# A change to a kernel

A Trainium2 kernel in Tile. Each change is traced through the code before it is run; then its result is given, and at the end why.

## The inputs

From the reference program:

~~~python
D_MODEL = 1024
BATCH = 1
SEQ = 1024
DEPTH = 1
CHUNK = 64
D_MIX = D_MODEL
D_HGRN = D_MIX // 2
D_CONV = D_MIX - D_HGRN
HGRN_HEAD_DIM = 128
HGRN_HEADS = D_HGRN // HGRN_HEAD_DIM
CONV_WIDTH = 3
CONV_GROUPS = 8
EPS = 1e-6
IN_COLS = 4 * D_HGRN + 4 * D_CONV
kernel_name = "hgrn2_shortconv_parallel_hybrid"
_drawn_inputs = setup_inputs
def setup_inputs(seed: int = 0) -> dict:
    key = jax.random.key(seed)
    ks = jax.random.split(key, 9)
    f32 = jnp.float32
    x = jax.random.normal(ks[0], (BATCH, SEQ, D_MODEL), f32)
    norm_gain = 1.0 + 0.02 * jax.random.normal(ks[1], (DEPTH, D_MODEL), f32)
    w_in = jax.random.normal(ks[2], (DEPTH, D_MODEL, IN_COLS), f32) * D_MODEL ** -0.5
    lb_logits = 1.0 + 0.1 * jax.random.normal(ks[3], (DEPTH + 1, D_HGRN), f32)
    conv_w = jax.random.normal(ks[4], (DEPTH, CONV_WIDTH, D_CONV), f32) * CONV_WIDTH ** -0.5
    hgrn_norm_gain = 1.0 + 0.02 * jax.random.normal(ks[5], (DEPTH, D_HGRN), f32)
    conv_norm_gain = 1.0 + 0.02 * jax.random.normal(ks[6], (DEPTH, D_CONV), f32)
    w_out = jax.random.normal(ks[7], (DEPTH, D_MIX, D_MODEL), f32) * D_MIX ** -0.5
    final_norm_gain = 1.0 + 0.02 * jax.random.normal(ks[8], (D_MODEL,), f32)
    return {"x": x, "norm_gain": norm_gain, "w_in": w_in, "lb_logits": lb_logits,
            "conv_w": conv_w, "hgrn_norm_gain": hgrn_norm_gain,
            "conv_norm_gain": conv_norm_gain, "w_out": w_out,
            "final_norm_gain": final_norm_gain}
def setup_inputs(seed=0):
    import zlib
    import numpy as np
    out = dict(_drawn_inputs(seed))
    spreads = {}
    factors = {}
    for name, (base, spread) in spreads.items():
        noise = np.random.default_rng([zlib.crc32(name.encode()), seed]).standard_normal(out[name].shape)
        drawn = base * np.exp(spread * noise) if base else spread * noise
        out[name] = __import__('jax').numpy.asarray(drawn.astype(out[name].dtype))
    for name, factor in factors.items():
        out[name] = (out[name] * factor).astype(out[name].dtype)
    return out
~~~

## The kernel

This version passes the check below.

~~~python
import heapq
from contextlib import ExitStack
import concourse.bass as bass
import concourse.tile as tile
from concourse import mybir
from concourse.masks import make_identity
from concourse._compat import with_exitstack
F32 = mybir.dt.float32
F32R = mybir.dt.float32r
I32 = mybir.dt.int32
AF = mybir.ActivationFunctionType
ALU = mybir.AluOpType
PSUM = bass.MemoryType.PSUM
P = 128
D = 1024
S = 1024
NK = D // P
NT = S // P
W = 512
NH = 4
CH = 64
EPS = 1e-6
NWARM = 8
STEP = 18
NLAG = 40
AHEAD = 200
TLAG = 6
C_NG, C_HLB, C_CW, C_CG, C_HG = 0, 8, 16, 28, 32
NCOL = 36
A11, A12, A22, S1, S2, S3, S4 = range(7)
OPERAND = {"M1": (A11, "B11"), "M2": (A12, "B21"), "M3": (S4, "B22"), "M4": (A22, "T4"), "M5": (S1, "T1"),
           "M6": (S2, "T2"), "M7": (S3, "T3")}
ORDER = ["M1", "M5", "M2", "M6", "M3", "M4", "M7"]
ORDER0 = ["M1", "M2", "M5", "M4", "M6", "M3", "M7"]
class Stream:
    def __init__(self, nc):
        self.T, self.n, self.heap, self.seq = nc.tensor, 0, [], 0
    def mm(self, *args, **kw):
        self.T.matmul(*args, **kw)
        self.n += 1
        if self.heap and self.heap[0][0] <= self.n:
            heapq.heappop(self.heap)[2]()
    def later(self, delay, fn):
        heapq.heappush(self.heap, (self.n + delay, self.seq, fn))
        self.seq += 1
    def flush(self):
        while self.heap:
            heapq.heappop(self.heap)[2]()
@with_exitstack
def hybrid_block(ctx: ExitStack, tc: tile.TileContext, xT, x, wv, wpair, wout, cols, fgain, out):
    nc = tc.nc
    A, V, G, T = nc.scalar, nc.vector, nc.gpsimd, nc.tensor
    const = ctx.enter_context(tc.tile_pool(name="const", bufs=1))
    hip = ctx.enter_context(tc.tile_pool(name="hip", bufs=5))
    lop = ctx.enter_context(tc.tile_pool(name="lop", bufs=5))
    rawp = ctx.enter_context(tc.tile_pool(name="rawp", bufs=4))
    tpool = ctx.enter_context(tc.tile_pool(name="tpool", bufs=3))
    tmp = ctx.enter_context(tc.tile_pool(name="tmp", bufs=8))
    qk = ctx.enter_context(tc.tile_pool(name="qk", bufs=2))
    sm = ctx.enter_context(tc.tile_pool(name="sm", bufs=2))
    dram = ctx.enter_context(tc.tile_pool(name="dram", bufs=2, space=bass.MemoryType.DRAM))
    psa = ctx.enter_context(tc.tile_pool(name="psa", bufs=1, space=PSUM))
    psb = ctx.enter_context(tc.tile_pool(name="psb", bufs=4, space=PSUM))
    ctx.enter_context(tc.manual_schedule(engines={mybir.EngineType.PE, mybir.EngineType.SP}))
    pe = Stream(nc)
    BUFS = {"tmp": 8, "keep": 4, "cn": 3}
    def t512(name, tag="tmp"):
        return tmp.tile([P, W], F32, tag=tag, name=name, bufs=BUFS[tag])
    def bank_a(i, name):
        return psa.tile([P, W], F32, tag=f"ps{i}", name=name)
    def f32(ap):
        return ap.bitcast(F32)
    XH = const.tile([P, 7, 4, W], F32R, name="XH")
    XL = const.tile([P, 7, 4, W], F32R, name="XL")
    rst = const.tile([P, NT], F32, name="rst")
    vo = const.tile([P, NT, W], F32, name="vo")
    mb = const.tile([P, 4, S], F32, name="mb")
    col = const.tile([P, NCOL], F32, name="col")
    epsc = const.tile([P, 1], F32, name="epsc")
    ones = const.tile([P, 1], F32, name="ones")
    zeros = const.tile([P, 1], F32, name="zeros")
    ident = const.tile([P, P], F32, name="ident")
    pa = [bank_a(t, f"pv{t}") for t in range(4)]
    V.memset(zeros, 0.0)
    V.memset(epsc, EPS)
    V.memset(ones, 1.0)
    for _ in range(NWARM):
        T.matmul(pa[3][:, :P], zeros.to_broadcast([P, P]), zeros.to_broadcast([P, P]), start=True, stop=True)
    make_identity(nc, ident)
    x0 = {}
    def x_at(hf, k):
        return x0[k] if hf == 0 else mb[:, k % 4, (k // 4) * W:(k // 4 + 1) * W]
    def v_parts(hf, k):
        b = ((S2, S1), (S3, S4))[hf][k // 4]
        return XH[:, b, k % 4, :], XL[:, b, k % 4, :]
    wvs = {}
    def split(hi, lo, src, eng=V):
        A.copy(hi, src)
        eng.tensor_tensor(lo, src, f32(hi), op=ALU.subtract)
    def load_wv(k):
        if k < 4:
            hi, lo = XH[:, A22, k, :], XL[:, A22, k, :]
        else:
            hi = hip.tile([P, W], F32R, tag="hi", name=f"wvh{k}")
            lo = lop.tile([P, W], F32R, tag="lo", name=f"wvl{k}")
        raw = rawp.tile([P, W], F32, tag="raw", name=f"wv{k}")
        nc.sync.dma_start(raw, wv[k])
        split(hi, lo, raw)
        wvs[k] = hi, lo
    sqacc = []
    V_ORDER = [range(NK), [4, 5, 6, 7, 0, 1, 2, 3]]
    def load_x(hf, k):
        if hf == 0:
            x0[k] = t512(f"x0_{k}")
        at = x_at(hf, k)
        hi, lo = v_parts(hf, k)
        g = col[:, C_NG + k:C_NG + k + 1]
        nc.sync.dma_start(at, xT[k, :, hf * W:(hf + 1) * W])
        if hf == 0 and k == 0:
            nc.sync.dma_start(col, cols)
        A.activation(hi, at, AF.Copy, scale=g)
        V.scalar_tensor_tensor(lo, at, g, f32(hi), op0=ALU.mult, op1=ALU.subtract)
        if hf == 1:
            i = V_ORDER[1].index(k)
            sq = t512(f"sx{k}", "cn" if i < 3 else "keep") if i < 7 else qk.tile([P, W], F32, tag="kh", name="sx")
            with tc.high_priority(AHEAD):
                A.activation(sq, at, AF.Square)
                if i == 0:
                    sqacc.append(sq)
                else:
                    G.tensor_tensor(sqacc[0], sqacc[0], sq, op=ALU.add)
    ssx = const.tile([P, 4], F32, name="ssx")
    def row_sum(t):
        xr = vo[:, 2 * t:2 * t + 2, :]
        nc.sync.dma_start(xr, x[t * P:(t + 1) * P, :].rearrange("p (a c) -> p a c", c=W))
        A.activation(xr, xr, AF.Square, accum_out=ssx[:, t:t + 1])
    def stats(hf):
        src = ssx
        if hf == 1:
            src = psb.tile([P, 4], F32, tag="ps", name="pst")
            for t in range(4):
                T.matmul(src[:, t:t + 1], sqacc[0][:, t * P:(t + 1) * P], ones, start=True, stop=True)
        r = rst[:, 4 * hf:4 * hf + 4]
        with tc.high_priority(AHEAD):
            A.activation(r, src, AF.Sqrt, bias=epsc, scale=1.0 / D)
            V.reciprocal(r, r)
    def normalise(hf):
        pr = psb.tile([P, W], F32, tag="ps", name=f"pr{hf}")
        for t in range(4):
            T.transpose(pr[:, t * P:(t + 1) * P], rst[:, 4 * hf + t:4 * hf + t + 1].to_broadcast([P, P]), ident)
        for k in (0, 4, 1, 5, 2, 6, 3, 7):
            at = x_at(hf, k)
            with tc.high_priority(AHEAD):
                V.scalar_tensor_tensor(at, at, col[:, C_NG + k:C_NG + k + 1], pr, op0=ALU.mult, op1=ALU.mult)
    def split_a(b, eng, ks=range(4)):
        for k in ks:
            at = x_at(*{A11: (0, k), A12: (0, k + 4), A22: (1, k + 4)}[b])
            split(XH[:, b, k, :], XL[:, b, k, :], at, eng)
    SUMS = {S3: ((0, 0), (0, 0), (1, 0), ALU.subtract), S1: ((1, 0), (1, 0), (1, 4), ALU.add),
            S2: ((1, 4), (1, 4), (0, 0), ALU.subtract), S4: ((0, 4), (0, 4), (1, 4), ALU.subtract)}
    def x_sum(which, k, eng):
        (h0, k0), (h1, k1), (h2, k2), op = SUMS[which]
        eng.tensor_tensor(x_at(h0, k + k0), x_at(h1, k + k1), x_at(h2, k + k2), op=op)
    def split_sum(which, k):
        h0, k0 = SUMS[which][0]
        split(XH[:, which, k, :], XL[:, which, k, :], x_at(h0, k + k0))
    def v_mms(hf, tiles, k):
        xh, xl = v_parts(hf, k)
        wh, wl = wvs[k]
        for t, p_ in enumerate(tiles):
            c = slice(t * P, (t + 1) * P)
            pe.mm(p_, xh[:, c], wh, start=(k == V_ORDER[hf][0]), stop=False)
            pe.mm(p_, xh[:, c], wl, start=False, stop=False)
            pe.mm(p_, xl[:, c], wh, start=False, stop=(k == V_ORDER[hf][-1]))
    def v_out(hf, tiles):
        for t, p_ in enumerate(tiles):
            with tc.high_priority(AHEAD):
                A.activation(vo[:, 4 * hf + t, :], p_, AF.Copy, scale=rst[:, 4 * hf + t:4 * hf + t + 1])
    pe.later(7 * 12 + 6, lambda: normalise(0))
    for k in range(NK):
        load_wv(k)
        load_x(0, k)
        if 2 <= k < 6:
            row_sum(k - 2)
        if k == NK - 1:
            stats(0)
        v_mms(0, pa, k)
    for k in V_ORDER[1]:
        load_x(1, k)
    pe.later(34, lambda: stats(1))
    pe.later(47, lambda: normalise(1))
    pb = [psb.tile([P, W], F32, tag="ps", name=f"pv{t}") for t in range(4, 7)]
    mask = const.tile([P, P], F32, name="mask")
    G.memset(mask, 1.0)
    G.affine_select(out=mask, in_=mask, pattern=[[1, P]], compare_op=ALU.is_ge, fill=0.0, base=0,
                    channel_multiplier=-1)
    bones = const.tile([P, 2], F32, name="bones")
    G.memset(bones, 0.0)
    G.memset(bones[0:64, 0:1], 1.0 / 64)
    G.memset(bones[64:128, 1:2], 1.0 / 64)
    NS = 3
    scbuf = [const.tile([P, P], F32, name=f"sc{i}") for i in range(NS)]
    for s_ in scbuf:
        G.memset(s_, 0.0)
    lbt = const.tile([P, 4, NH], F32, name="lbt")
    l0, l1 = col[:, C_HLB:C_HLB + NH], col[:, C_HLB + NH:C_HLB + 2 * NH]
    V.tensor_tensor(lbt[:, 0], l0, l1, op=ALU.max)
    V.tensor_tensor(lbt[:, 1], l0, lbt[:, 0], op=ALU.subtract)
    V.tensor_tensor(lbt[:, 2], l1, lbt[:, 0], op=ALU.subtract)
    ex = const.tile([P, 2, NH], F32, name="ex")
    A.activation(ex, lbt[:, 1:3], AF.Exp)
    V.tensor_tensor(lbt[:, 3], ex[:, 0], ex[:, 1], op=ALU.add)
    V.reciprocal(lbt[:, 3], lbt[:, 3])
    lb = const.tile([P, NH], F32, name="lb")
    V.tensor_tensor(lb, ex[:, 0], lbt[:, 3], op=ALU.mult)
    oml = const.tile([P, NH], F32, name="oml")
    V.tensor_scalar(oml, lb, -1.0, 1.0, op0=ALU.mult, op1=ALU.add)
    noml = const.tile([P, NH], F32, name="noml")
    V.tensor_scalar(noml, oml, -1.0, None, op0=ALU.mult)
    npair = wpair.shape[0]
    wops = {}
    def prep(n):
        b = {}
        for name, i in (("b11", 0), ("b12", 1), ("b21", 3), ("b22", 2)):
            b[name] = rawp.tile([P, W], F32, tag="raw", name=f"{name}_{n}")
            nc.sync.dma_start(b[name], wpair[n, i])
        ops = {}
        def part(name, src):
            hi = hip.tile([P, W], F32R, tag="hi", name=f"h{name}_{n}")
            lo = lop.tile([P, W], F32R, tag="lo", name=f"l{name}_{n}")
            split(hi, lo, src)
            ops[name] = hi, lo
        def diff(name, a, b_, eng):
            t = tpool.tile([P, W], F32, tag="t", name=f"{name}_{n}")
            eng.tensor_tensor(t, a, b_, op=ALU.subtract)
            return t
        t = {}
        def operand(name):
            if name not in t:
                t[name] = {
                    "T1": lambda: diff("t1", b["b12"], b["b11"], G),
                    "T2": lambda: diff("t2", b["b22"], operand("T1"), V),
                    "T3": lambda: diff("t3", b["b22"], b["b12"], V),
                    "T4": lambda: diff("t4", b["b21"], operand("T2"), G),
                }.get(name, lambda: b[name.lower()])()
            return t[name]
        for step in ORDER0 if n == 0 else ORDER:
            part(OPERAND[step][1], operand(OPERAND[step][1]))
        wops[n] = ops
    def product(ps, a, w, first):
        wh_, wl_ = w
        more = {} if first else {"skip_group_check": True}
        for k in range(4):
            c = slice(k * P, (k + 1) * P)
            pe.mm(ps, wh_[:, c], XH[:, a, k, :], start=(first and k == 0), stop=False, **more)
            pe.mm(ps, wh_[:, c], XL[:, a, k, :], start=False, stop=False, **more)
            pe.mm(ps, wl_[:, c], XH[:, a, k, :], start=False, stop=(k == 3), **more)
    free = [1, 2, 3, 0]
    def pair(n, c11, c12, c22, c21, mid=None):
        ops = wops.pop(n)
        ib, id_, ia, ie = free
        free[:] = [ia, id_, ie, ib]
        def keep(name, ps):
            t = t512(f"{name}_{n}", "keep")
            with tc.high_priority(AHEAD):
                A.copy(t, ps)
            return t
        banks = {key: bank_a(i, f"p{key}_{n}") for key, i in (("b", ib), ("d", id_), ("a", ia), ("e", ie))}
        kept = {}
        for i, step in enumerate(ORDER0 if n == 0 else ORDER):
            key, first, name = {"M1": ("b", True, "m1"), "M2": ("a", True, None), "M3": ("d", False, None),
                                "M4": ("e", True, "m4"), "M5": ("d", True, "m5"), "M6": ("b", False, "u2"),
                                "M7": ("b", False, None)}[step]
            ps = banks[key]
            product(ps, OPERAND[step][0], ops[OPERAND[step][1]], first)
            if name is not None:
                kept[name] = keep(name, ps)
            if step == "M2":
                c11(ps, kept["m1"])
            elif step == "M3":
                c12(ps, kept["u2"])
            elif step == "M7":
                c22(ps, kept["m5"])
                c21(ps, kept["m4"])
            if i == 2 and n + 1 < npair:
                prep(n + 1)
            if step == "M6" and mid is not None:
                mid()
    def add(out_, ps, t):
        V.tensor_tensor(out_, ps, t, op=ALU.add)
    def head(h, n):
        gates = [None, None]
        gts = sm.tile([P, NT, 2], F32, tag="gt", name=f"gt{h}")
        qhs = [qk.tile([P, W], F32, tag="qh", name=f"qh{h}_{hf}") for hf in range(2)]
        lbc, omc, nomc = lb[:, h:h + 1], oml[:, h:h + 1], noml[:, h:h + 1]
        def forget(hf):
            def on(ps, t):
                nm = f"{h}_{hf}"
                s_ = t512(f"f{nm}")
                add(s_, ps, t)
                A.activation(s_, s_, AF.Sigmoid)
                kh = qk.tile([P, W], F32, tag="kh", name=f"kh{nm}")
                A.activation(kh, s_, AF.Identity, scale=nomc, bias=omc)
                A.activation(s_, s_, AF.Identity, scale=omc, bias=lbc)
                e = t512(f"e{nm}")
                for c0 in range(0, W, CH):
                    V.tensor_tensor_scan(e[:, c0:c0 + CH], s_[:, c0:c0 + CH], zeros.to_broadcast([P, CH]), 1.0, op0=ALU.mult,
                                         op1=ALU.add)
                ei = t512(f"ei{nm}")
                for c0 in range(0, W, W // 4):
                    V.reciprocal(ei[:, c0:c0 + W // 4], e[:, c0:c0 + W // 4])
                ev = e.rearrange("p (a b c) -> p a b c", b=2, c=CH)
                eiv = ei.rearrange("p (a b c) -> p a b c", b=2, c=CH)
                gt = gts[:, 4 * hf:4 * hf + 4]
                A.copy(gt, ev[:, :, :, CH - 1])
                G.tensor_tensor(kh, kh, ei, op=ALU.mult)
                khv = kh.rearrange("p (a b c) -> p a b c", b=2, c=CH)
                G.tensor_tensor(khv[:, :, 0, :], khv[:, :, 0, :], gt[:, :, 0:1].to_broadcast([P, 4, CH]), op=ALU.mult)
                G.tensor_tensor(ev[:, :, 0, :], ev[:, :, 0, :], eiv[:, :, 0, CH - 1:CH].to_broadcast([P, 4, CH]),
                                op=ALU.mult)
                gates[hf] = kh, e
            return on
        def query(hf):
            def on(ps, t):
                add(qhs[hf], ps, t)
            return on
        pair(n, forget(0), query(0), query(1), forget(1))
        for hf in range(2):
            V.tensor_tensor(qhs[hf], qhs[hf], gates[hf][1], op=ALU.mult)
        gg = sm.tile([P, NT - 1], F32, tag="gg", name=f"gg{h}")
        V.tensor_tensor(gg, gts[:, 0:NT - 1, 1], gts[:, 1:NT, 0], op=ALU.mult)
        kts, states, decayed = {}, {}, {}
        def scores(pr):
            hf, a = divmod(pr, 4)
            n_ = f"{h}_{pr}"
            kp, qp = gates[hf][0][:, a * P:(a + 1) * P], qhs[hf][:, a * P:(a + 1) * P]
            psc = psb.tile([P, 2, P], F32, tag="ps", name=f"psc{n_}")
            T.matmul(psc[:, 0], kp, qp, start=True, stop=True)
            T.transpose(psc[:, 1], kp, ident)
            kts[pr] = sm.tile([P, P], F32, tag="kt", name=f"kt{n_}", bufs=3)
            with tc.high_priority(AHEAD):
                A.copy(kts[pr], psc[:, 1])
                V.copy_predicated(scbuf[(h * NT + pr) % NS], mask.bitcast(I32), psc[:, 0])
        def combine(pr):
            hf, a = divmod(pr, 4)
            n_ = f"{h}_{pr}"
            qp = qhs[hf][:, a * P:(a + 1) * P]
            vp = vo[:, pr, h * P:(h + 1) * P]
            sc, state = scbuf[(h * NT + pr) % NS], states.get(pr)
            po = psb.tile([P, 2, P], F32, tag="ps", name=f"po{n_}")
            if pr < NT - 1:
                T.matmul(po[:, 1], kts[pr], vp, start=True, stop=True)
            if state is not None:
                T.matmul(po[:, 0], qp, state, start=True, stop=False)
            T.matmul(po[:, 0], sc, vp, start=(state is None), stop=True)
            if pr < NT - 1:
                st = sm.tile([P, P], F32, tag="state", name=f"st{n_}")
                g = gg[:, pr:pr + 1]
                with tc.high_priority(AHEAD):
                    if state is None:
                        V.tensor_scalar(st, po[:, 1], g, None, op0=ALU.mult)
                    else:
                        V.scalar_tensor_tensor(st, po[:, 1], g, decayed[pr], op0=ALU.mult, op1=ALU.add)
                states[pr + 1] = st
                if pr < NT - 2:
                    decayed[pr + 1] = sm.tile([P, P], F32, tag="dec", name=f"dec{n_}")
                    A.activation(decayed[pr + 1], st, AF.Copy, scale=gg[:, pr + 1:pr + 2])
            A.copy(vp, po[:, 0])
            sq = sm.tile([P, P], F32, tag="sq", name=f"sq{n_}", bufs=1)
            A.activation(sq, po[:, 0], AF.Square, accum_out=ssa[:, h, pr:pr + 1])
            if pr < NT - 1:
                pe.later(STEP if pr else STEP + 8, lambda: combine(pr + 1))
                if pr < NT - 2:
                    pe.later(1, lambda: scores(pr + 2))
            else:
                head_norm(h)
        pe.later(20, lambda: scores(0))
        pe.later(30, lambda: scores(1))
        pe.later(50, lambda: combine(0))
    ssa = const.tile([P, NH, NT], F32, name="ssa")
    def head_norm(h):
        s = ssa[:, h, :]
        A.activation(s, s, AF.Sqrt, bias=epsc, scale=1.0 / P)
        V.reciprocal(s, s)
        for hf in range(2):
            ov = vo[:, 4 * hf:4 * hf + 4, h * P:(h + 1) * P]
            G.tensor_tensor(ov, ov, s[:, 4 * hf:4 * hf + 4].unsqueeze(2).to_broadcast([P, 4, P]), op=ALU.mult)
    def conv_y(j, hf):
        return mb[:, j, hf * W:(hf + 1) * W]
    def conv_in(j, n):
        cw = [col[:, C_CW + 3 * j + i:C_CW + 3 * j + i + 1] for i in range(3)]
        us = [t512(f"us{j}_{hf}") for hf in range(2)]
        def conv(hf):
            y, cu = conv_y(j, hf), us[hf]
            A.activation(y, cu, AF.Copy, scale=cw[2])
            for i in (1, 2):
                V.scalar_tensor_tensor(y[:, i:], cu[:, :W - i], cw[2 - i], y[:, i:], op0=ALU.mult, op1=ALU.add)
                if hf == 1:
                    V.scalar_tensor_tensor(y[:, :i], us[0][:, W - i:], cw[2 - i], y[:, :i], op0=ALU.mult, op1=ALU.add)
        c1 = t512(f"c{j}_1")
        def on_c0(ps, t):
            c0 = t512(f"c{j}_0")
            add(c0, ps, t)
            V.tensor_tensor(us[0], us[0], c0, op=ALU.mult)
            conv(0)
        def on_u1(ps, t):
            add(us[1], ps, t)
            V.tensor_tensor(us[1], us[1], c1, op=ALU.mult)
        pair(n, lambda ps, t: add(us[0], ps, t), on_c0, lambda ps, t: add(c1, ps, t), on_u1)
        conv(1)
    def conv_out(j, n):
        cg = col[:, C_CG + j:C_CG + j + 1]
        def norm(hf, sq):
            pss = psb.tile([P, 2, 4], F32, tag="ps", name=f"pss{j}_{hf}")
            for t in range(4):
                T.matmul(pss[:, :, t], sq[:, t * P:(t + 1) * P], bones, start=True, stop=True)
            r2 = sm.tile([P, 2, 4], F32, tag="r2", name=f"r2{j}_{hf}")
            A.activation(r2, pss, AF.Sqrt, bias=epsc, scale=1.0)
            V.reciprocal(r2, r2)
            rows = dram.tile([2, 4, P], F32, tag="rows", name=f"rows{j}_{hf}")
            nc.sync.dma_start(rows.rearrange("g t p -> p (g t)"), r2.rearrange("p g t -> p (g t)"))
            rs2 = t512(f"rs2{j}_{hf}", "cn")
            for g in range(2):
                nc.sync.dma_start(rs2[g * 64:(g + 1) * 64, :],
                                  rows[g].rearrange("t p -> (t p)").partition_broadcast(64))
            y = conv_y(j, hf)
            V.scalar_tensor_tensor(y, y, cg, rs2, op0=ALU.mult, op1=ALU.mult)
        def on_b(hf):
            def on(ps, t):
                nm = f"{j}_{hf}"
                y = conv_y(j, hf)
                b = t512(f"b{nm}", "cn")
                add(b, ps, t)
                V.tensor_tensor(y, y, b, op=ALU.mult)
                A.activation(b, y, AF.Square)
                pe.later(NLAG, lambda: norm(hf, b))
            return on
        def on_z(hf):
            def on(ps, t):
                nm = f"{j}_{hf}"
                y = conv_y(j, hf)
                z = t512(f"z{nm}")
                add(z, ps, t)
                sg = t512(f"sg{nm}")
                A.activation(sg, z, AF.Sigmoid)
                G.tensor_tensor(z, z, sg, op=ALU.mult)
                zs[hf] = z
                if hf == 0:
                    G.tensor_tensor(y, y, z, op=ALU.mult)
            return on
        zs = [None, None]
        def on_b1(ps, t):
            on_b(1)(ps, t)
            y = conv_y(j, 1)
            G.tensor_tensor(y, y, zs[1], op=ALU.mult)
        pair(n, on_b(0), on_z(0), on_z(1), on_b1)
    place = {4: (A11, 0), 5: (A11, 2), 6: (A12, 0), 7: (A12, 2), 0: (S2, 0), 1: (S2, 2), 2: (S1, 0), 3: (S1, 2)}
    def mixed(part, k, hf):
        b, u = place[k]
        return part[:, b, u + hf, :]
    def conv_split():
        for k in range(4, 8):
            for hf in range(2):
                hi = mixed(XH, k, hf)
                A.copy(hi, conv_y(k - 4, hf))
                V.tensor_tensor(mixed(XL, k, hf), conv_y(k - 4, hf), f32(hi), op=ALU.subtract)
    def gate_a(i, n, mid=None):
        todo = []
        def on(j, hf):
            def on_(ps, t):
                z = t512(f"za{j}_{hf}")
                sg = qk.tile([P, W], F32, tag="kh", name=f"sga{j}_{hf}")
                add(z, ps, t)
                A.activation(sg, z, AF.Sigmoid)
                G.tensor_tensor(z, z, sg, op=ALU.mult)
                def channels():
                    pt = psb.tile([P, W], F32, tag="ps", name=f"pt{j}_{hf}")
                    for t_ in range(4):
                        T.transpose(pt[:, t_ * P:(t_ + 1) * P], vo[:, 4 * hf + t_, j * P:(j + 1) * P], ident)
                    V.scalar_tensor_tensor(z, pt, col[:, C_HG + j:C_HG + j + 1], z, op0=ALU.mult, op1=ALU.mult)
                    todo.append((j, hf, z))
                pe.later(1, channels)
            return on_
        pair(n, on(2 * i, 0), on(2 * i + 1, 0), on(2 * i + 1, 1), on(2 * i, 1), mid)
        return todo
    def a_split(todo):
        for j, hf, z in todo:
            hi = mixed(XH, j, hf)
            A.copy(hi, z)
            V.tensor_tensor(mixed(XL, j, hf), z, f32(hi), op=ALU.subtract)
    p7 = bank_a(0, "pv7")
    v_out(0, pa)
    tiles = pb + [p7]
    for i, k in enumerate(V_ORDER[1]):
        v_mms(1, tiles, k)
        if i == 0:
            prep(0)
            split_a(A11, V)
        if i == 2:
            split_a(A12, G)
        if i == 3:
            for k_ in range(4):
                x_sum(S3, k_, V)
                x_sum(S1, k_, V)
                split_sum(S1, k_)
        if i >= 4:
            split_a(A22, G, [k])
    v_out(1, tiles)
    for k in range(4):
        x_sum(S2, k, V)
        split_sum(S2, k)
        x_sum(S4, k, G)
        split_sum(S4, k)
    for k in range(4):
        split_sum(S3, k)
    wo = {}
    OUT_ORDER = [4, 5, 6, 7, 0, 1, 2, 3]
    def load_out(n, k):
        i = OUT_ORDER.index(k)
        if n == 1:
            hi, lo = [part[:, (S3, A22)[i // 4], i % 4, :] for part in (XH, XL)]
        elif i >= 5:
            hi, lo = [part[:, S4, i - 5, :] for part in (XH, XL)]
        else:
            hi = hip.tile([P, W], F32R, tag="hi", name=f"woh{k}")
            lo = lop.tile([P, W], F32R, tag="lo", name=f"wol{k}")
        raw = rawp.tile([P, W], F32, tag="raw", name=f"wo{n}_{k}")
        nc.sync.dma_start(raw, wout[n, k])
        split(hi, lo, raw)
        wo[n, k] = hi, lo
    for h in range(NH):
        head(h, 3 * h)
        conv_in(h, 3 * h + 1)
        conv_out(h, 3 * h + 2)
    first = gate_a(0, 12)
    def mid():
        conv_split()
        a_split(first)
        for k in OUT_ORDER[:5]:
            load_out(0, k)
    second = gate_a(1, 13, mid)
    for k in OUT_ORDER[5:]:
        load_out(0, k)
    ssr = const.tile([P, 2, NT], F32, name="ssr")
    rf = const.tile([P, NT], F32, name="rf")
    groups = [[0, 1]] + [[t] for t in range(2, NT)]
    jobs = [(0, g) for g in groups] + [(1, [t]) for t in range(NT)]
    xres, r0, r1 = {}, {}, {}
    ssl = const.tile([P, 1], F32, name="ssl")
    def out_mms(ps, slots, n, ks, c0=0, c1=W):
        for k in ks:
            hi, lo = wo[n, k]
            wh, wl = hi[:, c0:c1], lo[:, c0:c1]
            for p_, t in zip(ps, slots):
                p_ = p_[:, c0:c1]
                c = slice(t % 4 * P, (t % 4 + 1) * P)
                xh, xl = mixed(XH, k, t // 4)[:, c], mixed(XL, k, t // 4)[:, c]
                pe.mm(p_, xh, wh, start=(k == OUT_ORDER[0]), stop=False)
                pe.mm(p_, xh, wl, start=False, stop=False)
                pe.mm(p_, xl, wh, start=False, stop=(k == OUT_ORDER[-1]))
    def residual(i):
        if i < len(jobs):
            n, g = jobs[i]
            for t in g:
                xres[n, t] = t512(f"xo{n}_{t}")
                nc.sync.dma_start(xres[n, t], x[t * P:(t + 1) * P, n * W:(n + 1) * W])
    residual(0)
    residual(1)
    gf = [tpool.tile([P, W], F32, tag="t", name=f"gf{n}") for n in range(2)]
    for n in range(2):
        nc.sync.dma_start(gf[n], fgain[n * W:(n + 1) * W].partition_broadcast(P))
    for i, (n, g) in enumerate(jobs):
        last = i == len(jobs) - 1
        for c0, c1 in [(0, W // 2), (W // 2, W)] if last else [(0, W)]:
            ps = []
            for t in g:
                ps.append(bank_a(free[0], f"po{n}_{t}_{c0}"))
                free.append(free.pop(0))
            if i == 0:
                out_mms(ps, g, n, OUT_ORDER[:6])
                pe.flush()
                a_split(second)
                for k in range(NK):
                    load_out(1, OUT_ORDER[k])
                out_mms(ps, g, n, OUT_ORDER[6:])
            else:
                out_mms(ps, g, n, OUT_ORDER, c0, c1)
            for t, po in zip(g, ps):
                xr = xres[n, t]
                if c0 == 0:
                    if n == 0:
                        r0[t] = vo[:, t, :]
                    else:
                        r1[t] = t512(f"r1_{t}")
                r = (r0 if n == 0 else r1)[t][:, c0:c1]
                V.tensor_tensor(r, po[:, c0:c1], xr[:, c0:c1], op=ALU.add)
                A.activation(xr[:, c0:c1], r, AF.Square, accum_out=ssr[:, n, t:t + 1] if c0 == 0 else ssl)
                if n == 0:
                    G.tensor_tensor(r, r, gf[0], op=ALU.mult)
                elif last:
                    V.tensor_tensor(r, r, gf[1][:, c0:c1], op=ALU.mult)
        residual(i + 2)
        if n == 0:
            continue
        t = g[0]
        rc, ot = rf[:, t:t + 1], out[t * P:(t + 1) * P, :]
        y0, y1 = t512(f"y0_{t}", "keep"), t512(f"y1_{t}", "keep")
        V.tensor_tensor(rc, ssr[:, 0, t:t + 1], ssr[:, 1, t:t + 1], op=ALU.add)
        if last:
            V.tensor_scalar(rc, rc, 1.0 / D, EPS, op0=ALU.mult, op1=ALU.add)
            A.activation(rc, ssl, AF.Sqrt, bias=rc, scale=1.0 / D)
            V.reciprocal(rc, rc)
            V.tensor_scalar(y0, r0[t], rc, None, op0=ALU.mult)
            nc.sync.dma_start(ot[:, :W], y0)
            A.activation(y1[:, :W // 2], r1[t][:, :W // 2], AF.Copy, scale=rc)
            V.tensor_scalar(y1[:, W // 2:], r1[t][:, W // 2:], rc, None, op0=ALU.mult)
            nc.sync.dma_start(ot[:, W:], y1)
        else:
            A.activation(rc, rc, AF.Sqrt, bias=epsc, scale=1.0 / D)
            V.reciprocal(rc, rc)
            V.scalar_tensor_tensor(y1, r1[t], rc, gf[1], op0=ALU.mult, op1=ALU.mult)
            A.activation(y0, r0[t], AF.Copy, scale=rc)
            nc.sync.dma_start(ot[:, :W], y0)
            nc.sync.dma_start(ot[:, W:], y1)
    pe.flush()
_OUT_SHAPE = (1, S, D)
def _pack(inputs):
    import numpy as np
    x = np.asarray(inputs["x"])[0]
    w = np.asarray(inputs["w_in"])[0]
    wo = np.asarray(inputs["w_out"])[0]
    def blocks(c0, c1):
        def one(half, c):
            return w[half * W:(half + 1) * W, c:c + P].reshape(4, P, P).transpose(1, 0, 2).reshape(P, W)
        return np.stack([one(0, c0), one(0, c1), one(1, c1), one(1, c0)])
    pairs = []
    for h in range(NH):
        pairs.append((W + h * P, h * P))
        pairs.append((4 * W + h * P, 6 * W + h * P))
        pairs.append((5 * W + h * P, 7 * W + h * P))
    pairs += [(3 * W, 3 * W + P), (3 * W + 2 * P, 3 * W + 3 * P)]
    lb = np.asarray(inputs["lb_logits"]).reshape(2, NH, P).transpose(2, 0, 1).reshape(P, 2 * NH)
    cw = np.asarray(inputs["conv_w"])[0].reshape(3, 4, P).transpose(2, 1, 0).reshape(P, 12)
    ng = np.asarray(inputs["norm_gain"])[0].reshape(NK, P).T
    cg = np.asarray(inputs["conv_norm_gain"])[0].reshape(4, P).T
    hg = np.asarray(inputs["hgrn_norm_gain"])[0].reshape(4, P).T
    c = np.ascontiguousarray
    return {
        "xT": c(x.T.reshape(NK, P, S)),
        "x": c(x),
        "wv": c(w[:, 2 * W:3 * W].reshape(NK, P, W)),
        "wpair": c(np.stack([blocks(*p) for p in pairs])),
        "wout": c(np.stack([wo[:, :W].reshape(NK, P, W), wo[:, W:].reshape(NK, P, W)])),
        "cols": c(np.concatenate([ng, lb, cw, cg, hg], axis=1)),
        "fgain": c(np.asarray(inputs["final_norm_gain"])),
    }
def kernel(**inputs):
    import concourse.bacc as bacc
    from concourse.bass_utils import run_bass_kernel_spmd
    arrays = _pack(inputs)
    nc = bacc.Bacc("TRN2", target_bir_lowering=False, num_devices=1, dynamic_dma_scratch_size=256)
    args = [nc.dram_tensor(k, a.shape, mybir.dt.from_np(a.dtype), kind="ExternalInput").ap()
            for k, a in arrays.items()]
    out = nc.dram_tensor("out", (S, D), F32, kind="ExternalOutput").ap()
    with tile.TileContext(nc, schedule_with_timeline_sim=True) as tc:
        hybrid_block(tc, *args, out)
    r = run_bass_kernel_spmd(nc, [arrays], core_ids=[0])
    return r.results[0]["out"].reshape(_OUT_SHAPE)
~~~

## The check

Each version is built for the chip and then run in the instruction-level simulator with its race detector on. The run must end, and the outputs must be finite and agree with the reference within bounds. A version can fail by a data race, a semaphore race, a deadlock, NaN or inf, wrong values, a read of memory that it has not written, or a refusal by the build. The simulator fills memory that was never written with NaN and refuses most reads of bytes that still belong to an earlier tile. Tile gives a tile its slot at its first write; tiles of one tag take their slots in the order in which the code first writes them, while other ready work may be reordered; a deadlock over slots is found when the kernel is built. The race detector takes semaphore waits and drains, with what follows from them, as order. Queue order serves between TensorE's matmuls and transposes, except in the row-tile case below; on another engine it does not order a compute instruction's write after an earlier compute instruction's read, whatever the distance. It also counts as data races, when nothing orders them, two engines on one PSUM bank and 32-partition quadrant, reads included; two matmuls from different row tiles of one tiling mode into one bank and quadrant; and two Pool instructions in which different Q7 cores both read or both write the same 16 partitions, the cores being counted from each operand's start partition. A wait on an engine's compute instruction covers its earlier compute instructions. Most reads of SBUF or PSUM bytes last written under another tensor's name are refused, padding included.

## Change 1, to the kernel above

~~~diff
--- before.py
+++ after.py
@@ -22,7 +22,7 @@
 EPS = 1e-6
 NWARM = 8
 STEP = 18
-NLAG = 40
+NLAG = 30
 AHEAD = 200
 TLAG = 6
 C_NG, C_HLB, C_CW, C_CG, C_HG = 0, 8, 16, 28, 32
@@ -51,16 +51,16 @@
     nc = tc.nc
     A, V, G, T = nc.scalar, nc.vector, nc.gpsimd, nc.tensor
     const = ctx.enter_context(tc.tile_pool(name="const", bufs=1))
-    hip = ctx.enter_context(tc.tile_pool(name="hip", bufs=5))
-    lop = ctx.enter_context(tc.tile_pool(name="lop", bufs=5))
+    hip = ctx.enter_context(tc.tile_pool(name="hip", bufs=6))
+    lop = ctx.enter_context(tc.tile_pool(name="lop", bufs=6))
     rawp = ctx.enter_context(tc.tile_pool(name="rawp", bufs=4))
-    tpool = ctx.enter_context(tc.tile_pool(name="tpool", bufs=3))
     tmp = ctx.enter_context(tc.tile_pool(name="tmp", bufs=8))
     qk = ctx.enter_context(tc.tile_pool(name="qk", bufs=2))
     sm = ctx.enter_context(tc.tile_pool(name="sm", bufs=2))
     dram = ctx.enter_context(tc.tile_pool(name="dram", bufs=2, space=bass.MemoryType.DRAM))
     psa = ctx.enter_context(tc.tile_pool(name="psa", bufs=1, space=PSUM))
-    psb = ctx.enter_context(tc.tile_pool(name="psb", bufs=4, space=PSUM))
+    psb = ctx.enter_context(tc.tile_pool(name="psb", bufs=2, space=PSUM))
+    pst = ctx.enter_context(tc.tile_pool(name="pst", bufs=2, space=PSUM))
     ctx.enter_context(tc.manual_schedule(engines={mybir.EngineType.PE, mybir.EngineType.SP}))
     pe = Stream(nc)
     BUFS = {"tmp": 8, "keep": 4, "cn": 3}
@@ -107,7 +107,6 @@
         nc.sync.dma_start(raw, wv[k])
         split(hi, lo, raw)
         wvs[k] = hi, lo
-    sqacc = []
     V_ORDER = [range(NK), [4, 5, 6, 7, 0, 1, 2, 3]]
     def load_x(hf, k):
         if hf == 0:
@@ -120,32 +119,26 @@
             nc.sync.dma_start(col, cols)
         A.activation(hi, at, AF.Copy, scale=g)
         V.scalar_tensor_tensor(lo, at, g, f32(hi), op0=ALU.mult, op1=ALU.subtract)
-        if hf == 1:
-            i = V_ORDER[1].index(k)
-            sq = t512(f"sx{k}", "cn" if i < 3 else "keep") if i < 7 else qk.tile([P, W], F32, tag="kh", name="sx")
-            with tc.high_priority(AHEAD):
-                A.activation(sq, at, AF.Square)
-                if i == 0:
-                    sqacc.append(sq)
-                else:
-                    G.tensor_tensor(sqacc[0], sqacc[0], sq, op=ALU.add)
-    ssx = const.tile([P, 4], F32, name="ssx")
+    ssx = const.tile([P, 2, 4], F32, name="ssx")
+    ssy = const.tile([P, 4], F32, name="ssy")
     def row_sum(t):
         xr = vo[:, 2 * t:2 * t + 2, :]
         nc.sync.dma_start(xr, x[t * P:(t + 1) * P, :].rearrange("p (a c) -> p a c", c=W))
-        A.activation(xr, xr, AF.Square, accum_out=ssx[:, t:t + 1])
+        A.activation(xr, xr, AF.Square, accum_out=ssx[:, 0, t:t + 1])
+    def half_row_sum(i):
+        t, a = divmod(i, 2)
+        xr = t512(f"xr{i}", "keep" if i < 4 else "cn") if i < 7 else qk.tile([P, W], F32, tag="kh", name="xr7")
+        nc.sync.dma_start(xr, x[(4 + t) * P:(5 + t) * P, a * W:(a + 1) * W])
+        A.activation(xr, xr, AF.Square, accum_out=(ssy if a else ssx[:, 1])[:, t:t + 1])
     def stats(hf):
-        src = ssx
-        if hf == 1:
-            src = psb.tile([P, 4], F32, tag="ps", name="pst")
-            for t in range(4):
-                T.matmul(src[:, t:t + 1], sqacc[0][:, t * P:(t + 1) * P], ones, start=True, stop=True)
         r = rst[:, 4 * hf:4 * hf + 4]
         with tc.high_priority(AHEAD):
-            A.activation(r, src, AF.Sqrt, bias=epsc, scale=1.0 / D)
+            if hf == 1:
+                V.tensor_tensor(ssx[:, 1], ssx[:, 1], ssy, op=ALU.add)
+            A.activation(r, ssx[:, hf], AF.Sqrt, bias=epsc, scale=1.0 / D)
             V.reciprocal(r, r)
     def normalise(hf):
-        pr = psb.tile([P, W], F32, tag="ps", name=f"pr{hf}")
+        pr = pst.tile([P, W], F32, tag="t", name=f"pr{hf}")
         for t in range(4):
             T.transpose(pr[:, t * P:(t + 1) * P], rst[:, 4 * hf + t:4 * hf + t + 1].to_broadcast([P, P]), ident)
         for k in (0, 4, 1, 5, 2, 6, 3, 7):
@@ -185,11 +178,14 @@
         if k == NK - 1:
             stats(0)
         v_mms(0, pa, k)
-    for k in V_ORDER[1]:
+    for i, k in enumerate(V_ORDER[1]):
         load_x(1, k)
-    pe.later(34, lambda: stats(1))
-    pe.later(47, lambda: normalise(1))
-    pb = [psb.tile([P, W], F32, tag="ps", name=f"pv{t}") for t in range(4, 7)]
+        if 1 <= i < 5:
+            half_row_sum(2 * i - 2)
+            half_row_sum(2 * i - 1)
+    stats(1)
+    pe.later(24, lambda: normalise(1))
+    pb = [psb.tile([P, W], F32, tag="ps", name=f"pv{t}") for t in range(4, 6)]
     mask = const.tile([P, P], F32, name="mask")
     G.memset(mask, 1.0)
     G.affine_select(out=mask, in_=mask, pattern=[[1, P]], compare_op=ALU.is_ge, fill=0.0, base=0,
@@ -230,18 +226,18 @@
             lo = lop.tile([P, W], F32R, tag="lo", name=f"l{name}_{n}")
             split(hi, lo, src)
             ops[name] = hi, lo
-        def diff(name, a, b_, eng):
-            t = tpool.tile([P, W], F32, tag="t", name=f"{name}_{n}")
-            eng.tensor_tensor(t, a, b_, op=ALU.subtract)
+        def diff(name, a, b_):
+            t = pst.tile([P, W], F32, tag="t", name=f"{name}_{n}")
+            V.tensor_tensor(t, a, b_, op=ALU.subtract)
             return t
         t = {}
         def operand(name):
             if name not in t:
                 t[name] = {
-                    "T1": lambda: diff("t1", b["b12"], b["b11"], G),
-                    "T2": lambda: diff("t2", b["b22"], operand("T1"), V),
-                    "T3": lambda: diff("t3", b["b22"], b["b12"], V),
-                    "T4": lambda: diff("t4", b["b21"], operand("T2"), G),
+                    "T1": lambda: diff("t1", b["b12"], b["b11"]),
+                    "T2": lambda: diff("t2", b["b22"], operand("T1")),
+                    "T3": lambda: diff("t3", b["b22"], b["b12"]),
+                    "T4": lambda: diff("t4", b["b21"], operand("T2")),
                 }.get(name, lambda: b[name.lower()])()
             return t[name]
         for step in ORDER0 if n == 0 else ORDER:
@@ -255,7 +251,7 @@
             pe.mm(ps, wh_[:, c], XH[:, a, k, :], start=(first and k == 0), stop=False, **more)
             pe.mm(ps, wh_[:, c], XL[:, a, k, :], start=False, stop=False, **more)
             pe.mm(ps, wl_[:, c], XH[:, a, k, :], start=False, stop=(k == 3), **more)
-    free = [1, 2, 3, 0]
+    free = [2, 0, 3, 1]
     def pair(n, c11, c12, c22, c21, mid=None):
         ops = wops.pop(n)
         ib, id_, ia, ie = free
@@ -411,20 +407,33 @@
     def conv_out(j, n):
         cg = col[:, C_CG + j:C_CG + j + 1]
         def norm(hf, sq):
-            pss = psb.tile([P, 2, 4], F32, tag="ps", name=f"pss{j}_{hf}")
+            nm = f"{j}_{hf}"
+            pss = psb.tile([P, 2, 4], F32, tag="ps", name=f"pss{nm}")
             for t in range(4):
                 T.matmul(pss[:, :, t], sq[:, t * P:(t + 1) * P], bones, start=True, stop=True)
-            r2 = sm.tile([P, 2, 4], F32, tag="r2", name=f"r2{j}_{hf}")
+            r2 = sm.tile([P, 2, 4], F32, tag="r2", name=f"r2{nm}")
             A.activation(r2, pss, AF.Sqrt, bias=epsc, scale=1.0)
             V.reciprocal(r2, r2)
-            rows = dram.tile([2, 4, P], F32, tag="rows", name=f"rows{j}_{hf}")
-            nc.sync.dma_start(rows.rearrange("g t p -> p (g t)"), r2.rearrange("p g t -> p (g t)"))
-            rs2 = t512(f"rs2{j}_{hf}", "cn")
-            for g in range(2):
-                nc.sync.dma_start(rs2[g * 64:(g + 1) * 64, :],
-                                  rows[g].rearrange("t p -> (t p)").partition_broadcast(64))
-            y = conv_y(j, hf)
-            V.scalar_tensor_tensor(y, y, cg, rs2, op0=ALU.mult, op1=ALU.mult)
+            def to_rows():
+                prr = psb.tile([2 * 4, P], F32, tag="ps", name=f"prr{nm}")
+                T.transpose(prr, r2.rearrange("p g t -> p (g t)"), ident)
+                rr = sm.tile([2 * 4, P], F32, tag="rr", name=f"rr{nm}", bufs=1)
+                A.copy(rr, prr)
+                pe.later(8, lambda: store(rr))
+            def store(rr):
+                rows = dram.tile([2 * 4, P], F32, tag="rows", name=f"rows{nm}")
+                nc.sync.dma_start(rows, rr)
+                pe.later(16, lambda: load(rows))
+            def load(rows):
+                rs2 = t512(f"rs2{nm}", "cn")
+                for g in range(2):
+                    nc.sync.dma_start(rs2[g * 64:(g + 1) * 64, :],
+                                      rows[g * 4:(g + 1) * 4].rearrange("t p -> (t p)").partition_broadcast(64))
+                pe.later(16, lambda: scale(rs2))
+            def scale(rs2):
+                y = conv_y(j, hf)
+                V.scalar_tensor_tensor(y, y, cg, rs2, op0=ALU.mult, op1=ALU.mult)
+            pe.later(14, to_rows)
         def on_b(hf):
             def on(ps, t):
                 nm = f"{j}_{hf}"
@@ -488,15 +497,14 @@
             hi = mixed(XH, j, hf)
             A.copy(hi, z)
             V.tensor_tensor(mixed(XL, j, hf), z, f32(hi), op=ALU.subtract)
-    p7 = bank_a(0, "pv7")
     v_out(0, pa)
-    tiles = pb + [p7]
+    tiles = pb + [bank_a(0, "pv6"), bank_a(1, "pv7")]
     for i, k in enumerate(V_ORDER[1]):
         v_mms(1, tiles, k)
         if i == 0:
-            prep(0)
             split_a(A11, V)
         if i == 2:
+            prep(0)
             split_a(A12, G)
         if i == 3:
             for k_ in range(4):
@@ -509,7 +517,7 @@
     for k in range(4):
         x_sum(S2, k, V)
         split_sum(S2, k)
-        x_sum(S4, k, G)
+        x_sum(S4, k, V)
         split_sum(S4, k)
     for k in range(4):
         split_sum(S3, k)
@@ -566,7 +574,7 @@
                 nc.sync.dma_start(xres[n, t], x[t * P:(t + 1) * P, n * W:(n + 1) * W])
     residual(0)
     residual(1)
-    gf = [tpool.tile([P, W], F32, tag="t", name=f"gf{n}") for n in range(2)]
+    gf = [qk.tile([P, W], F32, tag="qh", name=f"gf{n}") for n in range(2)]
     for n in range(2):
         nc.sync.dma_start(gf[n], fgain[n * W:(n + 1) * W].partition_broadcast(P))
     for i, (n, g) in enumerate(jobs):
~~~

### Trace

1. Hunks in order.
 - `NLAG` goes 40 to 30.
 - `hip`/`lop` go 5 to 6 slots. `tpool` is removed, `psb` goes 4 to 2 banks, and a new `pst` has 2 banks.
 - `sqacc` and the Pool sums are removed. `ssx` becomes `[P,2,4]`, and `ssy` and `half_row_sum` are new, on tags `keep`, `cn`, `kh`.
 - `stats` reads `ssx[:, hf]`, and `pr` moves to `pst` tag `t`.
 - `stats(1)` is called straight away, `normalise(1)` comes at +24, and `pb` has two tiles.
 - T1..T4 go to PSUM, all on V. `free` becomes `[2, 0, 3, 1]`.
 - `norm` is cut into five delayed stages with `prr` (PSUM), `rr` (SBUF, one slot) and `rows` `[8,P]`.
 - `pv6`, `pv7` take banks 0 and 1. `prep(0)` moves to i==2, the S4 sum moves to V, and `gf` moves to tag `qh`.

2. PSUM space. `psa` holds ps0..ps3 (4 banks), `psb` 2, `pst` 2. Each tile is at most 2 KiB: `[P, W]` F32 is exactly 2048 bytes. The total is 8 of 8 banks, so it fits.

3. SBUF space, in bytes per partition.
 - Large tiles: XH+XL 114688, vo 16384, mb 16384, hip+lop 24576, rawp 8192, tmp 15×2048=30720, qk 8192. Sum 219136.
 - Mid tiles: ident, mask and three scbuf 2560; kt 1536, state 1024, dec 1024, sq 512, rr 512. Small tiles come to about 1088. Total about 227392.
 - The old version had 6144 for `tpool`, 4096 less in hip/lop, and no rr or ssy (544), so it was 1504 larger at about 228896. The physical 229376 less the 256-byte scratch argument is 229120. The new total is below both.

4. Operands of T1..T4. T1 = b12−b11 (both SBUF), T2 = b22−T1 (one PSUM), T3 both SBUF, T4 = b21−T2 (one PSUM). The split uses `A.copy(hi, src)` and `tensor_tensor(lo, src, f32(hi))`, again one PSUM input. The Trainium skill limits a VectorE instruction to one PSUM tensor input and 4-byte writes; both hold. Does Pool still touch one of these? `diff` lost its engine argument, and `part` calls `split` with the default V. No Pool access remains.

5. Can ACT's copy of t1 and V's `b22 - t1` read one bank together? They are reads of one tile on two engines, and Tile serialises same-bank pairs of two engines within a tensor. The later V read of the split depends on `hi`. Closed.

6. Order of `pst` first writes. `pe.n` is 96 after eight trips of 12. `normalise(0)` fires at 90, inside k=7, after `stats(0)`. `normalise(1)` is due at 120, the last matmul of i==1, ahead of `prep(0)` at i==2. Code order is pr0, pr1, t1, t2, t4, t3. In ORDER0, t4 needs t1's slot; t1's readers are part T1 and the t2 diff, both earlier. t3 needs the slot of t4 or t2; their readers are part T4, the t4 diff and part T2, all earlier. In ORDER the parts run T1, B21, T2, B22, T4, T3; t4 again needs t1, t3 needs t2. t1 of the next pair needs t4's readers, already written.

7. `hip` slots. wvh4..7 take four and two are free. `prep(0)` makes seven parts: B11, B21 in the free slots, T1, T4, T2, B22 in the wv slots (last reads at i=0..3), and T3 after M1 releases hB11. M1 needs A11, B11 and bank 2 only, none behind T3. Part m waits for product m−6 in the same order as PE consumes, so no cycle forms. `prep(1)`'s raw DMAs wait for t3, written without waiting for hT3, and for splits already served.

8. Second-half sums. i=2t+a: i=0 gives rows 512..639, columns 0..511 into `ssx[:,1,0]`; i=3 gives rows 640..767, columns 512.. into `ssy[:,1]`; i=7 gives rows 896..1023 into `ssy[:,3]`. Every column of both is written before the add in `stats(1)`. The tiles take four `keep`, three `cn`, one `kh`, all first uses. Their DMAs wait for no PE work, so pr1's transposes cannot stall on SP. The sum over both halves divided by D is the reference mean.

9. Does anything read x half 1 before it is normalised? `split_a(A11)` at i==0 and A12 at i==2 read half 0. `ones` has lost its reader, which leaves nothing missing.

10. Banks. `v_out(0, pa)` precedes `bank_a(0,"pv6")`. Pair 0 gives M1 bank 2, M2 bank 3, M5 bank 0, M4 bank 1; banks 0 and 1 wait for `v_out(1)`, emitted earlier. `free` becomes [3,0,1,2]: still a permutation, with the last-drained bank going to `ie`.

11. `psb` with two slots. pv4, pv5 stay until `v_out(1)`; in between only `normalise` fires, and it uses `pst`. Later psc, po, pss, prr and pt each have their evacuation emitted in the same function as their PE writes. Those need kt (pr−3 read by combine(pr−3)), state (pr−2 read in combine(pr−1)), scbuf three back: all earlier in code. No release needs a later PE instruction.

12. Row path. r2 is `[128,8]`; `T.transpose(prr, ...)` gives `[8,128]`, row g*4+t, column token. `rows[g*4:(g+1)*4]` flattened is t*128+p, as before. K is 128, so a single row tile. `rr` has one slot: to_rows for hf 0 and 1 are 48 matmuls apart, and the store follows at +8, so a copy never waits for a store coded later. `rows` is a DRAM tile, with its loads at +16. `cn`: b0 is freed at norm, then b1, rs2_0, rs2_1 fit in three.

13. Is `scale` emitted before `conv_split`? For j=3, hf=1 with pair 11 ending at N: norm N+30, to_rows N+44, store N+52, load N+68, scale N+84. `mid` runs after M6 of pair 13, N+84+48=N+132. One pop per matmul shifts this by a few, inside 48. The multiplication by z commutes with the scale, and `sq` is a separate tile.

14. `gf` on `qh`. Head 3's combine(7) falls about 184 after pair 9 ends, inside pair 12, and `gf` is written after pair 13. No later `qh` tile exists. The S4 sum on V keeps its SBUF operands and code order.

15. Weighing. No fault has been found. The riskiest new access is the T chain in two PSUM banks shared with pr. It is closed by the reader order in `prep` and by `normalise(1)` at n=120. Remaining doubt lies in slot ordering under the scheduler. The forecast is a pass.

Verdict before the run: it passes the check (chance of passing: 86 in 100).

### Result

The version passed the check.

## Why change 1 passed

A near version deadlocked:

~~~text
DeadlockException: Deadlock detected!
Tile hB21_13_3417 (needed by I-3419, InstTensorCopy from kernel.py::98) is waiting for a slot of tag 'hi' of pool 'hip' (bufs=6); all of that tag's slots are held by hB11_13_3407, hB22_12_3187, hT1_13_3413, hT2_12_3183, hT3_12_3199, hT4_12_3193.
If the tiles on a line above must be live at the same time, raise bufs= for their tag or give some of them another tag.
  line 673, in kernel: with tile.TileContext(nc, schedule_with_timeline_sim=True) as tc:
~~~

From that version to this one:

~~~diff
--- before.py
+++ after.py
@@ -484,5 +484,5 @@
                 G.tensor_tensor(z, z, sg, op=ALU.mult)
                 def channels():
-                    pt = pst.tile([P, W], F32, tag="t", name=f"pt{j}_{hf}")
+                    pt = psb.tile([P, W], F32, tag="ps", name=f"pt{j}_{hf}")
                     for t_ in range(4):
                         T.transpose(pt[:, t_ * P:(t_ + 1) * P], vo[:, 4 * hf + t_, j * P:(j + 1) * P], ident)
~~~

The place most easily broken is `pt` in `gate_a`. After `M2` of pair 12, `c11` queues `pe.later(1, channels)`, then `prep(13)` is emitted at once. The channels fire one matmul into `M6`. So `pt` comes after `t1`, `t2`, `t4`, `t3` of pair 13.

In the near version `pt` shared tag `t` of `pst`, two banks. It needed the bank of `t4`, which is free only after the split into `hT4_13`. `hi` slots go in code order, and the message stops at `hB21_13`. Four of the six slots are held by `hT2_12`, `hB22_12`, `hT4_12`, `hT3_12`, whose products `M6`, `M3`, `M4`, `M7` are still unfinished on PE behind the transposes of `pt`; `hB11_13` and `hT1_13` hold the other two. PE waits for the bank, the bank for `hi`, `hi` for PE.

Here `psb.tile([P, W], F32, tag="ps", name=f"pt{j}_{hf}")` keeps `pt` on banks that earlier PE work and its evacuations release. The `pst` link of the cycle is inferred from code; the message lists only the `hi` holders. The deciding rule, slots by first write in code order with PE manually scheduled, comes from the stated check and the code.

The trace in hindsight. The forecast was right. Step 11 decided it: it puts `pt` among the `psb` tiles and finds "No release needs a later PE instruction", the property the near version lost. Steps 6 and 7 give the `t` and `hi` orders. Neither says what a PE-written tile in `pst` after `prep` would do. Recounted: normalise(1) at 120, to_rows 48 matmuls apart, scale at N+84 against mid at N+132, combine(7) at 184, SBUF 227392 bytes. The pass settles the doubt about slot ordering and shows that the SBUF total of step 3 fits. It settles nothing about the chip.

To carry over. When scratch tiles move into a small PSUM pool, list every tile of that tag in first-write order and check that no tile written by the in-order PE queue waits on one whose reader needs slots that later PE instructions must free.
